# A change to a kernel

A Trainium2 kernel in raw Bass. Each change is traced through the code before it is run; then its result is given, and at the end why.

## The inputs

From the reference program:

~~~python
D_MODEL = 1024
BATCH = 1
SEQ = 1024
DEPTH = 1
GRID_W = 64
CTX_LEN = 256
MIX_W = D_MODEL
GDN_W = MIX_W // 2
GDN_DK = 128
GDN_DV = 128
GDN_HEADS = GDN_W // GDN_DV
SSM_W = MIX_W - GDN_W
SSM_HEADDIM = 64
SSM_HEADS = SSM_W // SSM_HEADDIM
SSM_GROUPS = 2
SSM_STATE = 128
SHORT_CONV = 3
CHUNK = 64
D_FF = ((8 * D_MODEL // 3 + 127) // 128) * 128
FFN_CONV = 3
EPS = 1e-6
GDN_SPLITS = (GDN_HEADS * GDN_DK, GDN_HEADS * GDN_DK, GDN_HEADS * GDN_DV, GDN_W, 2 * GDN_HEADS, 2 * GDN_HEADS)
SSM_SPLITS = (SSM_W, SSM_W, SSM_GROUPS * SSM_STATE, SSM_GROUPS * SSM_STATE, 2 * SSM_HEADS)
IN_DIM = sum(GDN_SPLITS) + sum(SSM_SPLITS)
GDN_CONV_CH = 2 * GDN_HEADS * GDN_DK + GDN_HEADS * GDN_DV
SSM_CONV_CH = SSM_W + 2 * SSM_GROUPS * SSM_STATE
D_RNN = 1024
RNN_BLOCKS = 8
RNN_BLOCK_W = D_RNN // RNN_BLOCKS
CONV_W = 4
LRU_C = 8.0
N_HEADS = 8
QK_NOPE = 128
QK_ROPE = 64
QK_DIM = QK_NOPE + QK_ROPE
V_DIM = 128
Q_LORA = 256
KV_LORA = 256
ROPE_THETA = 10000.0
Q_BLOCK = 128
def setup_inputs(seed=0):
    out = dict(first_inputs(seed))
    for name, value in second_inputs(seed + 1).items():
        if name != "x":
            out[name + "_2"] = value
    return out
def setup_inputs(seed=0):
    import zlib
    import numpy as np
    out = dict(_drawn_inputs(seed))
    spreads = {}
    factors = {'ctx': 3.374,
     'c_ctx': 3.836,
     'gdn_norm_g': 2.763,
     'ssm_conv_b': 3.003,
     'ssm_norm_g': 2.704,
     'ffn_conv_b': 3.46,
     'lru_ba_2': 64.0,
     'lru_bx_2': 38.251,
     'q_norm_g_2': 4.246,
     'kv_norm_g_2': 2.754,
     'qk_norm_q_g_2': 4.05,
     'qk_norm_k_g_2': 4.253,
     'router_bg_2': 18.594,
     'router_be_2': 15.554,
     'conv_b_2': 4.267}
    for name, (base, spread) in spreads.items():
        noise = np.random.default_rng([zlib.crc32(name.encode()), seed]).standard_normal(out[name].shape)
        drawn = base * np.exp(spread * noise) if base else spread * noise
        out[name] = jnp.asarray(drawn.astype(out[name].dtype))
    for name, factor in factors.items():
        out[name] = (out[name] * factor).astype(out[name].dtype)
    return out
~~~

## The kernel

This version passes the check below. Parts that the changes do not touch are left out, as marked.

~~~python
import numpy as np
from contextlib import ExitStack, contextmanager
import concourse.bass as bass
from concourse import mybir
from concourse.alu_op_type import AluOpType as ALU
F32 = mybir.dt.float32
I32 = mybir.dt.int32
U32 = mybir.dt.uint32
ACT = mybir.ActivationFunctionType
AX = mybir.AxisListType
P = 128
BANK = 512
D = 1024
KT = D // P
SEQ, CTX = 1024, 256
NX, NC = SEQ // P, CTX // P
NT = NX + NC
T = SEQ + CTX
EPS = 1e-6
GH, SH, SG = 4, 8, 2
# ... lines 21 to 23 left out
NQKV, NXBC = 12, 8
# ... lines 25 to 27 left out
GRID = 64
# ... lines 29 to 36 left out
_n = 0
# ... lines 38 to 47 left out
_n = 0
# ... lines 49 to 58 left out
class Chain:
    def __init__(self, eng, sem, base=0):
        self.eng, self.sem, self.base, self.n = eng, sem, base, 0
# ... lines 62 to 67 left out
def stage(nc, *names):
    number = next(STAGE_NUMBERS)
    sems = [nc.alloc_semaphore(f"{n}_s{number}") for n in names]
# ... lines 71 to 73 left out
def chunks_of(total, first=0):
    out = [(0, first)] if first else []
    at = first
# ... lines 77 to 80 left out
def load_constants(nc, S, io, tri):
    with stage(nc, "consts_in") as (consts_in,):
        with nc.Block() as block:
            @block.sync
            def _(sp):
# ... lines 86 to 89 left out
                sp.dma_start(S.row[:, :], io["rows"].partition_broadcast(P)).then_inc(consts_in, 16)
                sp.wait_ge(consts_in, 80)
def front(nc, S, io, x_stage, h, high, low, pj):
    GROUP, N_W, N_U, FIRST = BANK, 3, 3, 4
    with ExitStack() as ctx, stage(
# ... lines 95 to 111 left out
        with nc.Block() as block:
            @block.sync
            def _(sp):
                for t in range(NT):
                    src = io["ctx"][t * P:(t + 1) * P, :] if t < NC else io["x"][(t - NC) * P:(t - NC + 1) * P, :]
                    sp.dma_start(rows[:, t, :], src).then_inc(rows_in[t], 16)
# ... lines 118 to 122 left out
                sp.dma_start(pj.raw[:, :, :], io["w_proj"][0]).then_inc(first_in, 16)
                sp.wait_ge(raw_stored, 16)
            @block.tensor
            def _(pe):
# ... lines 127 to 145 left out
                for t in range(NC, NT):
                    pe.wait_ge(rows_in[t], 16)
                    if t - NC >= N_U:
                        pe.wait_ge(raw_taken, t - NC - N_U + 1)
                    turn(t - NC, t).then_inc(raw_turned, 1)
# ... lines 151 to 165 left out
            def _(act):
                c0, e0 = VEC["c"][0], VEC["eps"][0]
                act.wait_ge(cleared, 1)
                nc.scalar.activation(sc[:, :, 0], S.vec[:, c0:c0 + KT], ACT.Silu).then_inc(silu_done, 1)
                nc.scalar.activation(sc[:, :, 1], S.vec[:, c0 + KT:c0 + 2 * KT], ACT.Silu).then_inc(silu_done, 1)
                for t in range(NT):
                    act.wait_ge(rows_in[t], 16)
                    if t >= 2:
                        act.wait_ge(squared, t - 1)
                    nc.scalar.activation(square[:, t % 2, :], rows[:, t, :], ACT.Square, accum_out=ss[:, t:t + 1]).then_inc(squared, 1)
                act.wait_ge(squared, NT)
                nc.scalar.activation(ss[:, :], ss[:, :], ACT.Sqrt, bias=S.vec[:, e0:e0 + 1], scale=1.0 / D).then_inc(rooted, 1)
                act.wait_ge(inverted, 1)
                for t in range(NT):
                    if t >= NC:
                        act.wait_ge(raw_turned, t - NC + 1)
                    nc.scalar.activation(rows[:, t, :], rows[:, t, :], ACT.Copy, scale=ss[:, t:t + 1]).then_inc(scaled, 1)
                    if t == NC:
                        act.wait_ge(raw_taken, NX)
                        act.dma_start(S.xT_dram[:, :, :], x_stage[:, :, CTX:T]).then_inc(raw_stored, 16)
# ... lines 186 to 190 left out
            def _(pool):
# ... lines 192 to 196 left out
                nc.gpsimd.tensor_copy(rounded(pj.high[:, :, :]), pj.raw[:, :, :]).then_inc(w_high_done, 1)
                pool.wait_ge(w_high_done, 2)
                nc.gpsimd.tensor_tensor(rounded(pj.low[:, :, :]), pj.raw[:, :, :], pj.high[:, :, :], ALU.subtract)
# ... lines 200 to 204 left out
            def _(dve):
# ... lines 206 to 208 left out
                for t in range(NC, NT):
                    dve.wait_ge(raw_turned, t - NC + 1)
                    nc.vector.tensor_copy(x_stage[:, :, cols(t)], ps_u[(t - NC) % N_U][:, :, :]).then_inc(raw_taken, 1)
# ... lines 212 to 230 left out
                for t in range(NT):
                    dve.wait_ge(turned, t + 1)
                    which = 1 if t < NC else 0
# ... lines 234 to 240 left out
N_TOK = 14
SLOTS = NT + NC
STEPS = NT
def over(ap, shape):
# ... lines 245 to 265 stand in the diff
        tile = lambda n, w: ctx.enter_context(nc.sbuf_tensor(f"pj_{n}", [P, KT, w], F32))
        self.ws, self.ws_high, self.ws_low = [tile(f"ws_{n}", 32) for n in ("raw", "high", "low")]
        self.raw, self.high, self.low = [tile(f"first_{n}", P) for n in ("raw", "high", "low")]
def projections(nc, S, io, tri, high, low, pj):
    tiles = projection_tiles()
    MODS, M0 = 4 * KT, 2 * KT
    N, RING = len(tiles), 4
    W2 = T + 3
    pads = [1, 2, 2]
    units = [m for m, t in enumerate(tiles) if t.unit]
    turned = [m for m, t in enumerate(tiles) if t.turns]
    stored = [m for m, t in enumerate(tiles) if t.feat is not None]
    convs = [m for m, t in enumerate(tiles) if t.conv is not None]
    with ExitStack() as ctx, stage(
            nc, "w_in0", "w_in1", "high_taken", "w_split", "chunk_done0", "chunk_done1", "chunk_done2", "free0", "free1",
            "free2", "convolved", "activated", "squared", "summed", "norms_taken", "rooted",
            "turn_done", "turn_free", *[f"feat_out{b}" for b in range(RING)], "tok_out0", "tok_out1", "small_turned", "small_taken", "gates_in",
# ... lines 283 to 286 left out
        (convolved, activated, squared, summed, norms_taken, rooted, turn_done, turn_free) = sems[10:18]
        feat_out, tok_out = sems[18:22], sems[22:24]
# ... lines 289 to 291 left out
        bank = lambda n: ctx.enter_context(nc.psum_tensor(f"pj_{n}", [P, BANK], F32))
        raw_w = [pj.raw, tile("w_raw1", [P, KT, P])]
# ... lines 294 to 297 left out
        raw, con = tile("raw", [P, 2, W2]), tile("con", [P, 2, W2])
        act_t = [tile(f"act{b}", [P, T]) for b in range(RING)]
        sq = tile("sq", [P, T])
        tok = [tile(f"tok{b}", [P, NT, P]) for b in range(2)]
        key_norm, key_inverse = tile("key_norm", [P, GH, NT]), tile("key_inverse", [P, GH, NT])
        sm_rows, sm = tile("small_rows", [32, T]), tile("small_tok", [P, NT, 32])
# ... lines 304 to 314 left out
        turns_before = lambda m: sum(len(tiles[n].turns) for n in range(m))
        uses_before = lambda m, c: 1 + sum(1 for n in range(m) for cc, _, _ in tiles[n].chunks if cc == c)
        count = lambda some, m: sum(1 for n in some if n < m)
        slot_uses = lambda m: sum(1 for n in turned if n < m and count(turned, n) % 2 == count(turned, m) % 2)
        slot_stores = lambda m, b: sum(1 for n in stored if n < m and n % RING == b)
        with nc.Block() as block:
            @block.sync
            def _(sp):
# ... lines 323 to 327 left out
                def load(m):
                    if m >= 3:
                        sp.wait_ge(w_split, m - 2)
                    sp.dma_start(raw_w[m % 2][:, :, :], io["w_proj"][m]).then_inc(w_in[m % 2], 16)
                def store(m):
# ... lines 333 to 340 stand in the diff
                        if t.z is not None:
                            sp.dma_start(S.z_dram[:, t.z, :], tok[b][:, NC:NT, :]).then_inc(tok_out[b], 32)
                        else:
                            sp.dma_start(S.tok_dram[:, t.tok, 0:T], tok[b][:, :, :]).then_inc(tok_out[b], 16)
                            sp.dma_start(S.tok_dram[:, t.tok, T:T + CTX], tok[b][:, 0:NC, :]).then_inc(tok_out[b], 16)
                for m in range(1, N):
# ... lines 347 to 353 left out
                    if m == N - 1:
                        sp.wait_ge(record_done, 1)
                        sp.dma_start(S.small_dram[:, 0:NT, :, :], small[:, :, :, :]).then_inc(gates_out, 16)
                        sp.dma_start(S.small_dram[:, NT:SLOTS, :, :], small[:, 0:NC, :, :]).then_inc(gates_out, 16)
                        sp.wait_ge(rows_taken, n_spans)
                        sp.dma_start(S.rows_dram[:, 0:T], rows[:, :]).then_inc(gates_out, 16)
                        sp.dma_start(S.rows_dram[:, T:T + CTX], rows[:, 0:CTX]).then_inc(gates_out, 16)
# ... lines 361 to 364 left out
                for b in range(RING):
                    sp.wait_ge(feat_out[b], 32 * slot_stores(N, b))
# ... lines 367 to 370 left out
            def _(pool):
                for m in range(1, N):
                    (w_high, w_low), w = parts[m % 2], raw_w[m % 2]
                    pool.wait_ge(w_in[m % 2], 16 * ((m + 1) // 2))
                    if m >= 2:
                        pool.wait_ge(chunk_done[2], m)
                        pool.wait_ge(convolved, count(convs, m - 1))
# ... lines 378 to 381 left out
            def _(pe):
# ... lines 383 to 388 left out
                def turn(m, which):
                    t = tiles[m]
                    for u in which:
                        if u >= len(t.turns):
# ... lines 393 to 400 left out
                        for i, a in enumerate(range(*t.turns[u])):
                            last = nc.tensor.transpose(ps_t[n % 2][:, i * P:(i + 1) * P], act_t[m % RING][:, a * P:(a + 1) * P], S.ident)
                        last.then_inc(turn_done, 1)
                def sums(m, part):
                    if m < 0 or not tiles[m].unit:
# ... lines 406 to 412 stand in the diff
                        last.then_inc(summed, 1)
                def decay_work(step):
                    if step == 0:
                        pe.wait_ge(gates_done, 1)
                        for d in range(2):
# ... lines 418 to 421 left out
                    elif 1 <= step <= n_spans:
                        a0, a1 = spans[step - 1]
                        pe.wait_ge(cols_taken, 1)
                        if step >= 3:
                            pe.wait_ge(rows_taken, step - 2)
                        for a in range(a0, a1):
# ... lines 428 to 434 stand in the diff
                        pe.wait_ge(w_split, m)
                    for i, (c, at, n) in enumerate(t.chunks):
                        pe.wait_ge(free[c], uses_before(m, c))
                        last = product(ps[c][:, 0:n], *parts[m % 2], at, n)
                        last.then_inc(chunk_done[c], 1)
                        if i == 0 and m == 0:
                            pe.wait_ge(free[1], 1)
                            pe.wait_ge(free[2], 1)
# ... lines 443 to 449 stand in the diff
                                turn(m - 2, (0, 1))
                        if c == 2:
                            sums(m - 1, 0)
                            if m >= 2:
# ... lines 454 to 458 left out
            def _(act):
                def taken(m, c):
                    act.wait_ge(chunk_done[c], uses_before(m, c) + 1)
                def keep_turned(m, which):
                    t = tiles[m]
                    b = count(turned, m) % 2
                    for u in which:
                        if u >= len(t.turns):
                            continue
                        n, (a0, a1) = turns_before(m) + u, t.turns[u]
# ... lines 469 to 471 left out
                        if t.conv is not None and 2 * GH <= t.conv < NQKV:
                            act.wait_ge(rooted, 1)
                            for i, a in enumerate(range(a0, a1)):
                                last = nc.scalar.activation(tok[b][:, a, :], ps_t[n % 2][:, i * P:(i + 1) * P], ACT.Copy,
                                                            scale=key_norm[:, t.conv - 2 * GH, a:a + 1])
                        else:
                            last = nc.scalar.activation(tok[b][:, a0:a1, :].rearrange("p a c -> p (a c)"), ps_t[n % 2][:, 0:(a1 - a0) * P],
# ... lines 479 to 483 left out
                def gate_activations():
# ... lines 485 to 487 left out
                    nc.scalar.activation(neg_a[:, :, 0:GH], S.row[:, r0:r0 + 8].rearrange("p (d h) -> p d h", d=2), ACT.Exp)
                    nc.scalar.activation(neg_a[:, :, GH:12], S.row[:, r1:r1 + 16].rearrange("p (d h) -> p d h", d=2),
                                         ACT.Exp).then_inc(act_done, 1)
                    for d in range(2):
                        last = nc.scalar.activation(small[:, :, d, C_BETA:C_BETA + GH], sm[:, :, 8 + 4 * d:12 + 4 * d], ACT.Sigmoid)
                    last.then_inc(act_done, 1)
# ... lines 494 to 500 stand in the diff
                    out = act_t[m % RING]
                    if m >= RING:
                        if tiles[m - RING].feat is not None:
                            act.wait_ge(feat_out[m % RING], 32 * slot_stores(m, m % RING))
                        if tiles[m - RING].turns:
                            act.wait_ge(turn_done, turns_before(m - RING + 1))
                    for c, at, n in t.chunks:
                        taken(m, c)
                        if t.z is not None:
                            last = nc.scalar.activation(out[:, at:at + n], ps[c][:, 0:n], ACT.Silu)
                        else:
                            if count(convs, m - 1):
# ... lines 513 to 519 stand in the diff
                            if m >= 2:
                                keep_turned(m - 2, (0, 1))
                        if c == 2 and m >= 2:
                            keep_turned(m - 2, (2,))
                    if m == 1:
# ... lines 525 to 534 left out
                        act.wait_ge(rows_turned, step)
                        nc.scalar.activation(rows[:, a0 * P:a1 * P], ps_b[step % 2][0:24, 0:(a1 - a0) * P], ACT.Copy).then_inc(rows_taken, 1)
                    if t.z is not None:
                        act.wait_ge(free[2], uses_before(m + 1, 2))
                        act.sem_inc(activated, 1)
# ... lines 540 to 553 stand in the diff
            def _(dve):
                link = Chain(dve, chain)
                tt, stt = nc.vector.tensor_tensor, nc.vector.scalar_tensor_tensor
                link(nc.vector.memset(raw[:, :, :], 0.0))
                dve.sem_inc(zeroed, 1)
                def gate_inputs():
                    r0, r1 = ROW["gdn_dt_bias"][0], ROW["ssm_dt_bias"][0]
                    dve.wait_ge(small_taken, 1)
                    for d in range(2):
                        tt(t_["u"][:, :, d, 0:GH], sm[:, :, 4 * d:4 * d + 4], under(S.row[:, r0 + 4 * d:r0 + 4 * d + 4], NT, GH), ALU.add)
                        link(tt(t_["u"][:, :, d, GH:12], sm[:, :, 16 + 8 * d:24 + 8 * d],
                                under(S.row[:, r1 + 8 * d:r1 + 8 * d + 8], NT, SH), ALU.add))
# ... lines 566 to 592 left out
                def norms():
                    dve.wait_ge(summed, U)
                    by_head = lambda first: ps_sum[:, first * NT:(first + GH) * NT].rearrange("p (h t) -> p h t", t=NT)
                    nc.vector.tensor_scalar(S.query_eps[:, :, :].rearrange("p t h -> p h t"), by_head(0)[:, :, NC:NT], EPS, EPS * P,
# ... lines 597 to 604 left out
                def modulate(i):
                    dve.wait_ge(mod_in[i % 2], 16 * (i // 2 + 1))
                    if i == 0:
                        dve.wait_ge(c_ready, 1)
                    link(tt(w_mod[i % 2][:, :], w_mod[i % 2][:, :], c_row[:, :], ALU.mult))
# ... lines 610 to 625 stand in the diff
                        gates()
                    if m == NORMS:
                        norms()
                    if m == DECAYS:
                        decay_columns()
# ... lines 631 to 652 left out
class DirectionSems:
    def __init__(self, sems):
        self.feat_in, self.rows_in, self.tok_in = sems[0:3], sems[3:5], sems[5:7]
        (self.masked, self.decay_done, self.pool_done, self.prods_done, self.raw_copied, self.bc_copied, self.mixed_done, self.ant_done,
         self.p_done, self.pm_done, self.xx_done, self.x_done, self.xt0_done, self.ks_done, self.r_done, self.y_done, self.y_copied,
         self.z_done, self.z_copied, self.v_done, self.vnew_done, self.new_done, self.state_done, self.qs_taken, self.out_ready,
         self.out_taken, self.yx_ready, self.yx_taken, self.off_ready, self.off_taken, self.hx_ready, self.step_done, self.kept_s,
         self.kept_h) = sems[7:]
class DirectionBuffers:
    def __init__(self, tile, d):
        self.feat = [tile(f"feat{j}{d}", N_FEAT * P) for j in range(3)]
        self.nums = [tile(f"nums{j}{d}", NSMALL) for j in range(3)]
        self.tok = [tile(f"tokp{j}{d}", N_TOK * P) for j in range(2)]
        self.DT = [tile(f"DT{d}{j}", 12 * P) for j in range(2)]
        self.QKT = [tile(f"QKT{d}{j}", GW) for j in range(2)]
        self.ANT = [tile(f"ANT{d}{j}", GW) for j in range(2)]
        self.BC, self.WT = tile(f"BC{d}", SG * P), tile(f"WT{d}", 2 * GW)
        self.XX, self.Pm = tile(f"XX{d}", 2 * GH * SP), tile(f"Pm{d}", GH * SP)
        self.X, self.XT = self.XX[:, 0:GH * SP], self.XX[:, GH * SP:2 * GH * SP]
        self.vnew, self.xde = tile(f"vnew{d}", GW), tile(f"xde{d}", GW)
        self.S, self.H = tile(f"S{d}", GW), tile(f"H{d}", GW)
        self.keptS, self.keptH = tile(f"keptS{d}", GW), tile(f"keptH{d}", GW)
        self.Z = tile(f"Z{d}", GW)
# ... lines 676 to 678 left out
def recurrences(nc, S, acc):
    names = DIRECTION_SEMS
    with ExitStack() as ctx, stage(nc, *[f"{n}_{d}" for d in range(2) for n in names], "chain", "zeroed",
# ... lines 682 to 688 left out
        bank = [[ctx.enter_context(nc.psum_tensor(f"bk{d}{n}", [P, BANK], F32)) for n in "abcd"] for d in range(2)]
# ... lines 690 to 692 left out
        gate_slot = lambda n: NC + GATED_EARLY[n]
# ... lines 694 to 700 left out
        heads = lambda ap: ap.rearrange("p (h c) -> p h c", c=P)
        h64 = lambda ap: ap.rearrange("p (h c) -> p h c", c=SP)
        feat = lambda s, d, n: buf[d].feat[s % 3][:, n * P:(n + 1) * P]
# ... lines 704 to 735 left out
        def load_features(eng, s, d):
            eng.dma_start(heads(buf[d].feat[s % 3][:, :])[:, feats(s), :],
                          S.feat_dram[:, feats(s), cols(s, d)]).then_inc(sem[d].feat_in[s % 3], 16)
# ... lines 739 to 742 left out
        with nc.Block() as block:
            @block.sync
            def _(sp):
                def gate_loads(n):
# ... lines 747 to 749 left out
                    sp.dma_start(heads(gate_z[b]), S.z_dram[:, :, t * P:(t + 1) * P]).then_inc(g_in[b], 16)
                    sp.dma_start(heads(gate_x[b]), S.tok_dram[:, 2 * GH:3 * GH, (NC + t) * P:(NC + t + 1) * P]).then_inc(g_in[b], 16)
# ... lines 752 to 956 left out
            def _(act):
# ... lines 958 to 965 left out
                def raw(s, d):
# ... lines 967 to 972 left out
                def group_raw(s, d):
# ... lines 974 to 978 left out
                    copy(buf[d].BC[:, :], bank[d][1][:, 0:SG * P]).then_inc(sem[d].bc_copied, 1)
# ... lines 980 to 988 left out
                def gate_roots(n):
                    act.wait_ge(y_gated, n + 1)
                    act.wait_ge(o_squared, n + 1)
                    nc.scalar.activation(gate_sq[n % 2], row_y(n), ACT.Square, accum_out=ss_of(n, 4, 1)).then_inc(y_squared, 1)
# ... lines 993 to 1028 left out
            def _(pool):
# ... lines 1030 to 1044 left out
                def mixed(s, d):
# ... lines 1046 to 1058 left out
                    mul(heads(QKT[:, :]), heads(QKT[:, :]), over(num(s, d, C_NBETA, 4), [P, 4, P])).then_inc(sem[d].mixed_done, 1)
                def right_sides(s, d):
# ... lines 1061 to 1063 left out
                    mul(heads(k_tok(s, d)), heads(k_tok(s, d)), over(num(s, d, C_EDB, 4), [P, 4, P])).then_inc(sem[d].pool_done, 1)
# ... lines 1065 to 1068 left out
                def kept_state(s, d):
# ... lines 1070 to 1072 left out
                    mul(heads(B.keptS[:, :]), heads(B.S[:, :]), over(ec(s, d, 12, 4), [P, 4, P])).then_inc(sem[d].kept_s, 1)
# ... lines 1074 to 1078 left out
                def gate_weighted(n):
                    pool.wait_ge(g_in[n % 2], 32 * (n // 2 + 1))
                    mul(h64(gate_x[n % 2]), h64(gate_x[n % 2]), over(S.row[:, d0:d0 + 8], [P, 8, SP])).then_inc(g_weighted, 1)
                def gate_scaled(n):
                    pool.wait_ge(g_inverted, n + 1)
                    pool.wait_ge(o_gated, n + 1)
                    mul(heads(row_o(n)), heads(row_o(n)), over(ss_of(n, 0, 4), [P, 4, P])).then_inc(g_scaled, 1)
# ... lines 1086 to 1305 left out
class Source:
    def __init__(self, high, x, low):
        self.high, self.x, self.low = high, x, low
    def part(self, first, n):
        return Source(self.high[:, 0:n, :], self.x[:, first:first + n, :], self.low[:, first:first + n, :])
def high_parts(nc, act, src, high_done):
    for k in range(src.x.shape[1]):
        nc.scalar.activation(rounded(src.high[:, k, :]), src.x[:, k, :], ACT.Copy).then_inc(high_done, 1)
def low_parts(nc, dve, src, high_done, low_done):
    for k in range(src.x.shape[1]):
        dve.wait_ge(high_done, k + 1)
        nc.vector.tensor_tensor(rounded(src.low[:, k, :]), src.x[:, k, :], src.high[:, k, :], ALU.subtract).then_inc(low_done, 1)
def mix_out(nc, S, io, acc, mix, h, w_first, ff_parts, xT, spare, stream, ps_ff):
    FIRST = SEQ // (2 * P)
    with ExitStack() as ctx, stage(nc, "in0", "in1", "w_in0", "w_in1", "w_high_done", "w_split", "x_weighted", "y_gated", "o_gated", "summed",
# ... lines 1321 to 1331 left out
        raw = [spare[:, 2 + b, :].rearrange("p (k c) -> p k c", c=P) for b in range(2)]
        ff_raw = [spare[:, b, :].rearrange("p (k c) -> p k c", c=P) for b in range(2)]
        middle = lambda c: slice(1, 3) if c == 0 else slice(0, 4, 3)
        part = lambda ap, c: ap.rearrange("p (a c) -> p a c", c=2 * P)[:, middle(c), :]
        pieces = lambda ap: ap.rearrange("p (a c) -> p a c", c=2 * P)
        TURNED = sorted(GATED_EARLY) + [t for t in range(NX) if t not in GATED_EARLY]
# ... lines 1338 to 1342 left out
        sq, y_rows = sqr, [y_row, acc_sq]
# ... lines 1344 to 1348 left out
        heads = lambda ap: ap.rearrange("p (h c) -> p h c", c=P)
# ... lines 1350 to 1353 left out
        with nc.Block() as block:
            @block.sync
            def _(sp):
                def gates(j):
# ... lines 1358 to 1361 left out
                    sp.dma_start(xs[b].rearrange("p (n c) -> p n c", c=P),
                                 S.tok_dram[:, 2 * GH:3 * GH, (NC + t) * P:(NC + t + 1) * P]).then_inc(loaded[b], 16)
                def weights(m):
                    if m >= 2:
                        sp.wait_ge(w_split, m - 1)
                    sp.dma_start(raw[m % 2][:, :, :], feature_tiles(io["w_out"])[:, :, m * P:(m + 1) * P]).then_inc(w_in[m % 2], 16)
# ... lines 1368 to 1403 left out
            def _(pool):
                mul = lambda out, a, b: nc.gpsimd.tensor_tensor(out, a, b, ALU.mult)
                def weighted(j):
                    pool.wait_ge(loaded[j % 2], 32 * (j // 2 + 1))
                    mul(h64(xs[j % 2]), h64(xs[j % 2]), over(S.row[:, d0:d0 + 8], [P, 8, SP])).then_inc(x_weighted, 1)
# ... lines 1409 to 1417 left out
                for c in range(2):
                    for m in range(1, KT):
                        pool.wait_ge(squared, c * KT + m + 1)
# ... lines 1421 to 1497 left out
            def _(act):
                def squares(j):
# ... lines 1500 to 1504 left out
                    nc.scalar.activation(z[j % 2][:, GW:2 * GW], xs[j % 2], ACT.Square, accum_out=ss[:, j % 2, 4:5]).then_inc(summed, 1)
                def roots(j):
                    act.wait_ge(summed, j + 1)
                    for n in range(GH):
                        nc.scalar.activation(ss[:, j % 2, n:n + 1], ss[:, j % 2, n:n + 1], ACT.Sqrt,
                                             bias=S.query_eps[:, TURNED[FIRST + j], n:n + 1], scale=1.0 / P)
# ... lines 1511 to 1518 left out
                def weight_high(m):
                    act.wait_ge(w_in[m % 2], 16 * (m // 2 + 1))
                    nc.scalar.activation(rounded(w[m][0][:, :, :]), raw[m % 2][:, :, :], ACT.Copy).then_inc(w_high_done, 1)
                def square(i):
                    c, m = i // KT, i % KT
                    act.wait_ge(added, i + 1)
                    if m == 0:
                        if c:
                            act.wait_ge(token_sums, 1)
                        nc.scalar.activation(pieces(acc_sq[:, :]), part(xT[:, m, :], c), ACT.Square).then_inc(squared, 1)
                    else:
                        if i >= 2 and m >= 2 or c:
                            act.wait_ge(collected, c * (KT - 1) + m - 1)
                        nc.scalar.activation(pieces(sqr[:, :]), part(xT[:, m, :], c), ACT.Square).then_inc(squared, 1)
# ... lines 1533 to 1535 left out
                def norm_high(c, k):
                    act.wait_ge(t_done, c * KT + k + 1)
                    nc.scalar.activation(rounded(part(h.high[:, k, :], c)), part(h.x[:, k, :], c), ACT.Identity, bias=shift(k)).then_inc(h_high, 1)
# ... lines 1539 to 1561 left out
            def _(dve):
# ... lines 1563 to 1583 left out
                def weight_low(m):
                    dve.wait_ge(w_high_done, m + 1)
                    tt(rounded(w[m][1][:, :, :]), raw[m % 2][:, :, :], w[m][0][:, :, :], ALU.subtract).then_inc(w_split, 1)
# ... lines 1587 to 1643 left out
class Tables:
    def __init__(self, at, first):
        row = lambda n, i: at(f"tables_{n}", [P, SEQ], first + i * SEQ * 4)
        self.rot, self.kr, self.factor = row("rot", 0), row("kr", 1), row("factor", 2)
        self.tok = at("tables_tok", [P, 2 * NX], first + 3 * SEQ * 4)
def feed_forward(nc, S, io, parts, h, hidden, gu, xT, u, spare, stream, ps, tables, w_head, place):
    GATED, sets = 2 * FT, 4
    PARTS = [(0, 8), (8, 7), (15, 7)]
    N = GATED + len(PARTS) * KT
# ... lines 1653 to 1663 left out
        (first, n), m = PARTS[(t - GATED) // KT], (t - GATED) % KT
        return feature_tiles(io["ffn_w_down"][first * P:(first + n) * P, :])[:, :, m * P:(m + 1) * P], n
    with ExitStack() as ctx, stage(nc, "w_in0", "w_in1", "high_taken", "w_split", "tile_done", "free0", "free1", "free2", "free3", "convolved", "activated", "zeroed", "slot_read", "hid_high", "hid_low", "x_in",
# ... lines 1667 to 1678 left out
        raw = [as_weights(spare[:, 1 + b, :]) for b in range(2)]
# ... lines 1680 to 1684 left out
        con = spare[:, 0, :].rearrange("p (r c) -> p r c", c=GRID)
        squares = [gu[:, 8 + i, :] for i in range(4)]
        sums = [gu[:, 12, :], gu[:, 13, :]]
        rot, kr, factor, tok = tables.rot, tables.kr, tables.factor, tables.tok
        ang, k, z, ints = gu[:, 18, :], gu[:, 19, :], gu[:, 21, :], gu[:, 20, :].bitcast(I32)
        lat, sq = spare, place
# ... lines 1691 to 1697 left out
        with nc.Block() as block:
# ... lines 1699 to 1714 left out
            def _(pool):
                def collect(m):
                    for i in range(2):
                        pool.wait_ge(squared, 2 * m + i + 1)
# ... lines 1719 to 1733 left out
                nc.gpsimd.tensor_tensor(sq[:, 1, :], sq[:, 1, :], sq[:, 2, :], ALU.add).then_inc(keys_joined, 1)
            @block.tensor
            def _(pe):
# ... lines 1737 to 1743 left out
                for t in range(N):
                    n = weights(t)[1]
                    part = (t - GATED) // KT
                    src = h if t < GATED else hidden.part(*PARTS[part])
# ... lines 1748 to 1838 left out
            def _(act):
# ... lines 1840 to 1850 left out
                for f in range(FT + 1):
                    if f >= 1:
                        act.wait_ge(convolved, f)
                        nc.scalar.activation(con[:, :, :], con[:, :, :], ACT.Silu, bias=S.vec[:, cb + f - 1:cb + f]).then_inc(activated, 1)
# ... lines 1855 to 1863 left out
                def u_part(m):
                    act.wait_ge(u_formed, m + 1)
                    act.wait_ge(x_out[m], 16)
                    act.wait_ge(squared, 2 * m + 2)
                    nc.scalar.activation(rounded(u.high[:, m, :]), u.x[:, m, :], ACT.Copy).then_inc(u_high, 1)
                for m in range(KT):
# ... lines 1870 to 1873 left out
                    nc.scalar.activation(squares[2 * (m % 2)], xT[:, m, :], ACT.Square).then_inc(squared, 1)
                    nc.scalar.activation(squares[2 * (m % 2) + 1], xT[:, m, :], ACT.Square, scale=S.vec[:, fg + m:fg + m + 1]).then_inc(squared, 1)
                    u_part(m)
                def latent(i):
                    act.wait_ge(tile_done, N + i + 1)
                    rows, out = ROPE if i == 0 else P, lat_ps[i % 2]
                    nc.scalar.activation(halves(sq[0:rows, i, :]), out[0:rows, :, :], ACT.Square).then_inc(lat_squared, 1)
# ... lines 1881 to 1900 left out
            def _(dve):
# ... lines 1902 to 1909 left out
                for f in range(FT):
# ... lines 1911 to 1913 left out
                    for tap in range(9):
# ... lines 1915 to 1920 left out
                        else:
                            stt(con[:, :, :], shifted, weight, con[:, :, :], ALU.mult, ALU.add).then_inc(convolved, 1)
# ... lines 1923 to 2006 left out
def mla_heads(nc, S, io, lat, u, tables, qk, oT, w_head):
    scale, UPH = float(QK) ** -0.5, len(HEAD_UNITS)
    units = [(h, b) for h in range(NH) for b in BLOCK_ORDER]
    rot, kr, tok = tables.rot, tables.kr, tables.tok
    U = len(units)
    with ExitStack() as ctx, stage(
# ... lines 2013 to 2024 left out
        sq = tile("sq", [P, 3, SEQ])
# ... lines 2026 to 2033 left out
        with nc.Block() as block:
# ... lines 2035 to 2041 left out
            def _(pe):
# ... lines 2043 to 2067 left out
                def sums(h, i, first):
                    if i == 0:
                        pe.wait_ge(joined, h + 1)
                    else:
                        pe.wait_ge(squared, 3 * (h + 1))
# ... lines 2073 to 2077 left out
                def scores(u):
                    h, b = units[u]
                    if u % NX == 0:
                        pe.wait_ge(head_ready, h + 1)
                        pe.wait_ge(squared, 3 * (h + 1))
# ... lines 2083 to 2136 left out
            def _(act):
                def head_unit(h, j):
                    kind, c = HEAD_UNITS[j]
                    n = UPH * h + j
                    src = pj[n % 2]
                    if kind in ("q", "k"):
# ... lines 2143 to 2147 left out
                        if c == 1:
                            act.wait_ge(free[n % 2], n // 2 + 1)
                            act.sem_inc(squared, 1)
                    elif kind == "q_rope":
                        act.wait_ge(unit_done, n + 1)
                        nc.scalar.activation(sq[0:ROPE, 1, half(c)], src[0:ROPE, :], ACT.Square).then_inc(rope_squared, 1)
                        if c == 1:
                            act.wait_ge(rope_squared, 2 * (h + 1))
                            act.sem_inc(squared, 1)
# ... lines 2157 to 2186 left out
            def _(pool):
# ... lines 2188 to 2193 left out
                for h in range(NH):
                    for k in (range(2) if h == 1 else range(h, h + 1) if h else ()):
                        scale_u(k)
                    pool.wait_ge(squared, 3 * h + 2)
                    nc.gpsimd.tensor_tensor(sq[0:ROPE, 0, :], sq[0:ROPE, 0, :], sq[0:ROPE, 1, :], ALU.add).then_inc(joined, 1)
            @block.vector
            def _(dve):
# ... lines 2201 to 2204 left out
                def head_unit(h, j):
                    kind, c = HEAD_UNITS[j]
                    n = UPH * h + j
                    src, done = pj[n % 2], free[n % 2]
# ... lines 2209 to 2264 left out
def branch(nc, S, io, u, o, merged, merged_parts, xr, xr_parts, temps, xT, spare, stream, w0):
    w_in2 = feature_tiles(io["w_in_2"])
    G, X, Y, R, W = 0, 2 * KT, 3 * KT, 4 * KT, 6 * KT
    N = 7 * KT
# ... lines 2269 to 2287 left out
    with ExitStack() as ctx, stage(nc, "w_in0", "w_in1", "high_taken", "w_split", "tile_done", "free0", "free1", "o_high_done", "o_low_done",
# ... lines 2289 to 2298 left out
        raw = [spare[:, 1 + b, :].rearrange("p (k c) -> p k c", c=P) for b in range(2)]
# ... lines 2300 to 2303 left out
        ps = [ctx.enter_context(nc.psum_tensor(f"ps_br{b}", [P, 2, BANK], F32)) for b in range(2)]
        ps_lru = ctx.enter_context(nc.psum_tensor("ps_lru", [P, 2, 2 * BANK], F32))
        r, g, a, e2 = [lambda b, i=i: temps[:, 4 * b + i, :] for i in range(4)]
        row = [spare[:, 0, :], spare[:, 3, :]]
# ... lines 2308 to 2317 left out
        with nc.Block() as block:
# ... lines 2319 to 2356 left out
            def _(pe):
# ... lines 2358 to 2422 left out
                for c in range(2):
                    tiles = range(c * NX // 2, (c + 1) * NX // 2)
# ... lines 2425 to 2430 left out
            def _(act):
                def unit(n):
# ... lines 2433 to 2491 left out
            def _(dve):
                tt, stt, ts = nc.vector.tensor_tensor, nc.vector.scalar_tensor_tensor, nc.vector.tensor_scalar
                link = Chain(dve, chain)
                def convolve(m):
                    dve.wait_ge(tile_done, X + m + 1)
                    tap = lambda j: S.vec[:, cw + j * KT + m:cw + j * KT + m + 1]
                    out, src = xr[:, m, :], whole(ps[m % 2][:, :, :])
# ... lines 2499 to 2504 left out
                def unit(n):
# ... lines 2506 to 2577 left out
PAIRS = 48
# ... lines 2579 to 2583 left out
QUARTERS = 4
SEGMENT = D // QUARTERS
SQUARE = P // QUARTERS
def experts(nc, S, io, xT, spare, w0, third):
    E, J, W13 = NE, EPG, KT * 2 * DE
    with ExitStack() as ctx, stage(
# ... lines 2590 to 2606 left out
        ids, table, tok = tile("ids", [P, 2 * NX], I32), tile("table", [P, PAIRS], I32), tile("tok", [P, QUARTERS, PAIRS], U32)
# ... lines 2608 to 2628 left out
        rank, whole, past, first, high = [tile(n, [P, 2 * NX]) for n in ("rank", "whole", "past", "first", "high")]
# ... lines 2630 to 2642 left out
        both, before = rt("both", [P, NX, E]), rt("cum", [P, NX + 1, E])
# ... lines 2644 to 2660 left out
        unit = lambda n: io["exp_w"][n * P:(n + 1) * P, :]
        expert_of = lambda b, a: 4 * (b // 3) + 2 * (b % 3) + a
        with nc.Block() as block:
# ... lines 2664 to 2760 left out
                    nc.tensor.matmul(ps_rank[:, :, :], S.mat[:, MAT["before"], :], both[:, :, :], start=True, stop=False)
# ... lines 2762 to 2866 left out
            def _(dve):
# ... lines 2868 to 3009 left out
                for t in range(NX):
                    dve.wait_ge(tile_in[t], 48)
                    row = h_back[:, t * D:(t + 1) * D]
                    link(stt(row, y_back[t][:, 0:D], gates[:, t:t + 1], row, ALU.mult, ALU.add))
                    stt(row, y_back[t][:, D:2 * D], gates[:, NX + t:NX + t + 1], row, ALU.mult, ALU.add).then_inc(added, 1)
def build_program(nc, io):
    with ExitStack() as ctx:
        dram = lambda n, shape: nc.dram_tensor(n, shape, F32, kind="Internal").ap()
        tile = lambda n, shape, dt=F32: ctx.enter_context(nc.sbuf_tensor(n, shape, dt))
        S = Shared()
        S.mat, S.vec, S.row = tile("mat", [P, NMAT, P]), tile("vec", [P, NVEC]), tile("row", [P, NROW])
        S.lvl = tile("lvl", [P, 2 * LEVELS + 1, SP])
        S.mod, S.fac, S.first_norm = tile("mod", [P, 2, 48]), tile("fac", [P, 3, KT]), tile("first_norm", [P, NX])
        S.query_eps = S.mod[:, 1, 2 * KT:6 * KT].rearrange("p (t h) -> p t h", h=GH)
        S.xT_dram = dram("xT_scratch", (P, KT, SEQ))
        S.z_dram = dram("z_scratch", (P, 2 * GH, SEQ))
        S.feat_dram = dram("feat_scratch", (P, N_FEAT, SLOTS * P))
        S.tok_dram = dram("tok_scratch", (P, N_TOK, SLOTS * P))
        S.small_dram = dram("small_scratch", (P, SLOTS, 2, NSMALL))
        S.rows_dram = dram("rows_scratch", (24, SLOTS * P))
        S.xn_dram = dram("xn_scratch", (SEQ, D))
        S.h_dram = dram("h_scratch", (SEQ, D))
        S.y_dram = dram("y_scratch", (2 * SEQ, D))
        S.ident, S.ones = S.mat[:, MAT["ident"], :], S.mat[:, MAT["ones"], :]
# ... lines 3034 to 3044 left out
        chunks = chunks_of(SEQ)
# ... lines 3046 to 3110 left out
def _layout(a):
# ... lines 3112 to 3134 left out
    for n, (at, w) in VEC.items():
        vecs[:, at:at + w] = vec[n]
    row = {n: f(n).reshape(-1) for n in ("gdn_dt_bias", "ssm_dt_bias", "gdn_A_log", "ssm_A_log", "ssm_D")}
# ... lines 3138 to 3143 left out
    for n, (at, w) in ROW.items():
# ... lines 3145 to 3158 left out
    heads = []
# ... lines 3160 to 3171 left out
def kernel(**inputs):
# ... lines 3173 to 3176 left out
    io = {n[3:-5]: nc.dram_tensor(n, v.shape, mybir.dt.from_np(v.dtype), kind="ExternalInput").ap()
          for n, v in arrays.items()}
    io["out"] = nc.dram_tensor("out_0_dram", (SEQ, D), F32, kind="ExternalOutput").ap()
# ... lines 3180 to 3182 left out
~~~

## The check

Each version is built for the chip and then run in the instruction-level simulator with its race detector on. The run must end, and the outputs must be finite and agree with the reference within bounds. A version can fail by a data race, a semaphore race, a deadlock, NaN or inf, wrong values, a read of memory that it has not written, or a refusal by the build. The simulator fills memory that was never written with NaN and refuses most reads of bytes that still belong to an earlier tile.

## Change 1, to the kernel above

~~~diff
--- before.py
+++ after.py
@@ -245,21 +245,22 @@
     return ap.unsqueeze(2).to_broadcast(shape)
 def under(ap, n, m):
     return ap.unsqueeze(1).to_broadcast([P, n, m])
+WHOLE = [(0, 0, CTX), (1, CTX, BANK), (2, CTX + BANK, BANK)]
 class ProjectionTile:
-    def __init__(self, conv=None, feat=None, tok=None, unit=False, z=None):
-        self.conv, self.feat, self.tok, self.unit, self.z = conv, feat, tok, unit, z
-        self.chunks = [(0, 0, CTX), (1, CTX, BANK), (2, CTX + BANK, BANK)] if z is None else [(1, CTX, BANK), (2, CTX + BANK, BANK)]
-        first = 0 if z is None else NC
-        self.turns = [(a, min(a + 4, NT)) for a in range(first, NT, 4)] if tok is not None or z is not None else []
+    def __init__(self, conv=None, feat=None, tok=None, unit=False, z=None, context=True):
+        self.conv, self.feat, self.tok, self.unit, self.z, self.context = conv, feat, tok, unit, z, context
+        self.chunks = WHOLE if context else WHOLE[1:]
+        self.first = 0 if context else NC
+        self.turns = [(a, min(a + 4, NT)) for a in range(self.first, NT, 4)] if tok is not None or z is not None else []
 def projection_tiles():
     heads = range(GH)
-    q = [ProjectionTile(conv=h, feat=h, unit=True) for h in heads]
+    q = [ProjectionTile(conv=h, feat=h, unit=True, context=False) for h in heads]
     k = [ProjectionTile(conv=GH + h, feat=GH + h, tok=h, unit=True) for h in heads]
     v = [ProjectionTile(conv=2 * GH + h, tok=GH + h) for h in heads]
     x = [ProjectionTile(conv=NQKV + h, tok=2 * GH + h) for h in heads]
     b = [ProjectionTile(conv=NQKV + 4 + g, feat=8 + g, tok=12 + g) for g in range(SG)]
-    c = [ProjectionTile(conv=NQKV + 6 + g, feat=10 + g) for g in range(SG)]
-    z = [ProjectionTile(z=m) for m in range(2 * GH)]
+    c = [ProjectionTile(conv=NQKV + 6 + g, feat=10 + g, context=False) for g in range(SG)]
+    z = [ProjectionTile(z=m, context=False) for m in range(2 * GH)]
     return [t for pair in zip(q + k, z) for t in pair] + v + x + b + c
 class FirstWeights:
     def __init__(self, ctx, nc):
@@ -333,8 +334,11 @@
                     t, src = tiles[m], act_t[m % RING]
                     if t.feat is not None:
                         sp.wait_ge(activated, m + 1)
-                        sp.dma_start(S.feat_dram[:, t.feat, 0:T], src[:, :]).then_inc(feat_out[m % RING], 16)
-                        sp.dma_start(S.feat_dram[:, t.feat, T:T + CTX], src[:, 0:CTX]).then_inc(feat_out[m % RING], 16)
+                        if t.context:
+                            sp.dma_start(S.feat_dram[:, t.feat, 0:T], src[:, :]).then_inc(feat_out[m % RING], 16)
+                            sp.dma_start(S.feat_dram[:, t.feat, T:T + CTX], src[:, 0:CTX]).then_inc(feat_out[m % RING], 16)
+                        else:
+                            sp.dma_start(S.feat_dram[:, t.feat, CTX:T], src[:, CTX:T]).then_inc(feat_out[m % RING], 32)
                     if t.turns:
                         b = count(turned, m) % 2
                         sp.wait_ge(turn_free, turns_before(m + 1))
@@ -406,7 +410,8 @@
                         return
                     u = count(units, m)
                     pe.wait_ge(squared, u + 1)
-                    for a in range(part * NT // 2, (part + 1) * NT // 2):
+                    middle = (tiles[m].first + NT) // 2
+                    for a in range(*((tiles[m].first, middle), (middle, NT))[part]):
                         last = nc.tensor.matmul(ps_sum[:, u * NT + a:u * NT + a + 1], sq[:, a * P:(a + 1) * P], S.ones[:, 0:1],
                                                 start=True, stop=True)
                     if part == 1:
@@ -428,7 +433,7 @@
                             last = nc.tensor.transpose(ps_b[step % 2][0:24, (a - a0) * P:(a - a0 + 1) * P],
                                                        g_cum[:, a, :, :].rearrange("p d h -> p (d h)"), S.ident)
                         last.then_inc(rows_turned, 1)
-                for c, at, n in tiles[0].chunks:
+                for c, at, n in WHOLE:
                     product(ps[c][0:32, 0:n], ws_high, ws_low, at, n).then_inc(chunk_done[c], 1)
                 for m, t in enumerate(tiles):
                     if m >= 1:
@@ -443,7 +448,7 @@
                             for a in range(NT):
                                 last = nc.tensor.transpose(ps_t[0][:, a * 32:(a + 1) * 32], sm_rows[:, a * P:(a + 1) * P], S.ident[0:32, 0:32])
                             last.then_inc(small_turned, 1)
-                        if c == 0:
+                        if i == 0 and t.z is None:
                             sums(m - 2, 1)
                         if c == 1:
                             if m >= 2:
@@ -494,7 +499,7 @@
                 act.wait_ge(zeroed, 1)
                 act.wait_ge(c_in, 16)
                 nc.scalar.activation(c_row[:, :], c_row[:, :], ACT.Silu).then_inc(c_ready, 1)
-                for c, at, n in tiles[0].chunks:
+                for c, at, n in WHOLE:
                     act.wait_ge(chunk_done[c], 1)
                     nc.scalar.activation(sm_rows[:, at:at + n], ps[c][0:32, 0:n], ACT.Copy).then_inc(free[c], 1)
                 for m, t in enumerate(tiles):
@@ -513,7 +518,7 @@
                                 act.wait_ge(convolved, count(convs, m - 1))
                             last = nc.scalar.activation(raw[:, m % 2, at + pads[c]:at + pads[c] + n], ps[c][:, 0:n], ACT.Copy)
                         last.then_inc(free[c], 1)
-                        if m == 0 and c == 0:
+                        if m == 0 and c == 1:
                             act.wait_ge(small_turned, 1)
                             nc.scalar.activation(sm[:, :, :].rearrange("p t c -> p (t c)"), ps_t[0][:, 0:NT * 32], ACT.Copy).then_inc(small_taken, 1)
                         if c == 1:
@@ -540,14 +545,15 @@
                         continue
                     act.wait_ge(convolved, count(convs, m + 1))
                     bias = 0.0 if t.conv < NQKV else S.vec[:, VEC["ssm_conv_b"][0] + t.conv - NQKV:VEC["ssm_conv_b"][0] + t.conv - NQKV + 1]
-                    nc.scalar.activation(out[:, 0:CTX], con[:, m % 2, 1:1 + CTX], ACT.Silu, bias=bias)
+                    if t.context:
+                        nc.scalar.activation(out[:, 0:CTX], con[:, m % 2, 1:1 + CTX], ACT.Silu, bias=bias)
                     nc.scalar.activation(out[:, CTX:T], con[:, m % 2, CTX + 2:T + 2], ACT.Silu, bias=bias).then_inc(activated, 1)
                     if t.unit:
                         u = count(units, m)
                         act.wait_ge(activated, m + 1)
                         if u >= 1:
                             act.wait_ge(summed, u)
-                        nc.scalar.activation(sq[:, :], out[:, :], ACT.Square).then_inc(squared, 1)
+                        nc.scalar.activation(sq[:, t.first * P:T], out[:, t.first * P:T], ACT.Square).then_inc(squared, 1)
                 for m in (N - 2, N - 1):
                     keep_turned(m, (0, 1, 2))
             @block.vector
@@ -610,16 +616,17 @@
                     nc.vector.reduce_sum(S.mod[:, 0, M0 + i:M0 + i + 1], w_mod[i % 2][:, :], AX.X).then_inc(mod_used, 1)
                 for m, t in enumerate(tiles):
                     if t.conv is not None:
-                        for c in range(3):
+                        for c, _at, _n in t.chunks:
                             dve.wait_ge(free[c], uses_before(m + 1, c))
                         if m >= 2:
                             dve.wait_ge(activated, m - 1)
                         at, n = (VEC["gdn_conv_w"][0] + t.conv, NQKV) if t.conv < NQKV else (VEC["ssm_conv_w"][0] + t.conv - NQKV, NXBC)
                         tap = lambda j: S.vec[:, at + j * n:at + j * n + 1]
-                        row, out = raw[:, m % 2, :], con[:, m % 2, 1:W2 - 1]
-                        link(nc.vector.tensor_scalar(out, row[:, 1:W2 - 1], tap(1), None, ALU.mult))
-                        link(stt(out, row[:, 0:W2 - 2], tap(0), out, ALU.mult, ALU.add))
-                        stt(out, row[:, 2:W2], tap(2), out, ALU.mult, ALU.add).then_inc(convolved, 1)
+                        a = 1 if t.context else CTX + 2
+                        row, out = raw[:, m % 2, :], con[:, m % 2, a:W2 - 1]
+                        link(nc.vector.tensor_scalar(out, row[:, a:W2 - 1], tap(1), None, ALU.mult))
+                        link(stt(out, row[:, a - 1:W2 - 2], tap(0), out, ALU.mult, ALU.add))
+                        stt(out, row[:, a + 1:W2], tap(2), out, ALU.mult, ALU.add).then_inc(convolved, 1)
                     if m == 0:
                         gate_inputs()
                     if m == 2:
~~~

### Trace

1. The hunks, in order.
 - `WHOLE` and `ProjectionTile.context`/`first`: q, c and z tiles get chunks 1 and 2 only, with `first = NC = 2`.
 - `store`: a q or c tile sends one DMA of columns 256:1280 with an increment of 32 on `feat_out`.
 - `sums`: the loop bounds over `sq` and the `ps_sum` columns follow `first`.
 - PE small product: it loops over `WHOLE`.
 - PE condition for `sums(m - 2, 1)`: `i == 0 and t.z is None`.
 - ACT small copies: they loop over `WHOLE`, and the `small_turned` wait moves to `c == 1`.
 - ACT silu and square: the context part is skipped and `sq` is written from `t.first * P`.
 - DVE convolution: the waits follow `t.chunks`, and the start column is `a`.

2. Tile order. `zip(q + k, z)` puts q0..q3 at m = 0, 2, 4, 6, k at 8..14, z at the odd m up to 15, v at 16..19, x at 20..23, b at 24, 25 and c at 26, 27. So N = 28. The first tile with chunk 0 is m = 8.

3. Does the chunk-0 handshake still count right? The small product increments `chunk_done[0]` to 1, and ACT increments `free[0]` to 1. At m = 8, `uses_before(8, 0)` is 1 + 0 = 1, so PE waits for `free[0]` >= 1 and raises `chunk_done[0]` to 2. ACT's `taken(8, 0)` waits for 2. At m = 10 the PE wait is 2, and ACT's copy for m = 8 supplied the second increment. At m = 25, chunk 0 has been used by 4 k, 4 v, 4 x and b0, giving 14; the increments are the same 1 + 13. Every tile still uses chunks 1 and 2, so Pool's `chunk_done[2], m` keeps its meaning. All of these waits are met.

4. Small transposes. At m = 0 the loop starts with c = 1: PE waits `free[1]` >= 1, runs the product, then waits `free[1]` and `free[2]` >= 1 and transposes all of `sm_rows`. The former wait on `free[0]` at this point is gone. Is columns 0:256 of `sm_rows` written by then? ACT issues the three copies in the order of `WHOLE`, chunk 0 first, each incrementing at completion. The Trainium skill's PSUM page says the ScalarE queue is strict FIFO; `free[2]` comes from the third copy, two behind the chunk-0 copy. The passing kernel signals several ACT writes by the last one throughout, as in `last.then_inc(act_done, 1)`. That orders the read.

5. Could moving `act.wait_ge(small_turned, 1)` to c = 1 deadlock? ACT at m = 0 takes chunk 1 when `chunk_done[1]` = 2, copies it, and waits. PE has passed that product and needs only `free[1]` and `free[2]` >= 1, already given, to transpose and signal. No cycle. `ps_t[0]` is next a turn target for z0, at m = 3 after chunk 1, where PE has waited for `free[1]` >= `uses_before(3, 1)` = 4. The fourth increment is ACT's copy for tile 2, issued behind the copy out of `ps_t[0]`, so the bank is not overwritten early.

6. DVE geometry. W2 = 1283. Chunk 0 lands at 1:257 of `raw`, and chunks 1 and 2 at 258:770 and 770:1282. With context, a = 1 gives the former slices. Without it a = 258: output 258:1282, taps from 258:1282, 257:1281 and 259:1283, each 1024 wide. Positions 257 and 1282 are never written by ACT and keep the zero of the memset. ACT reads `con` at CTX + 2 : T + 2 = 258:1282, exactly what was written. The free waits cover both written chunks. For m = 2, `uses_before(3, 1)` is 4: small, q0, z0, q1.

7. Can `con` or `raw` be overwritten too soon? `activated, m - 1` before the convolution and `convolved, count(convs, m - 1)` before the raw copy are unchanged. Each tile with a convolution still gives one increment of each kind, since the skipped silu was the one without an increment. Position 257 is written by no tile, so a later switch from q to k in the same slot leaves the padding intact. This suspicion closes.

8. Sums. For q0, ACT writes `sq` 256:1280. `middle` = (2 + 10) // 2 = 6, so part 0 covers a = 2..5 and part 1 covers 6..9. For k, `middle` = 5: 0..4, then 5..9, as before. Part 0 runs in tile m + 1 at c = 2, and part 1 in tile m + 2 at i = 0. At m = 2 this runs `sums(0, 1)` after chunk 1. At m = 16 (v0) it runs `sums(14, 1)`, the eighth increment of `summed`. For m = 17 tile 15 is not a unit, so it returns. Former code reached the same tiles through c = 0.

9. Is there a cycle between `squared` and `summed`? ACT's square of q1 (u = 1) waits for `summed` >= 1, which PE gives in tile 2 after chunk 1, once `squared` = 1 from ACT's tile 0. The next PE chunk waits on `free[2]` from tile 1, also behind ACT. Nothing in that path waits for q1's square. No cycle appears.

10. `ps_sum` columns 0 and 1 of each q unit are now unwritten. The printed reader takes `by_head(0)[:, :, NC:NT]`, columns 2..9 only. Keys, units 4..7, write all ten. The remaining lines of `norms` are left out; `key_norm` has GH heads and needs only keys.

11. `act_t` and its store. q0's slot holds valid data only in 256:1280, and the DMA reads just that, after `activated` >= 1. Source and destination are both [128, 1024]. The increment of 32 equals the two former increments. The DMA skill page says a larger multiple of 16 has its excess added by the sequencer, so 16 need not mean landed, but 32 cannot be reached without every engine's count. Waits use `32 * slot_stores`: k0 at m = 8 waits on slot 0 for 64, supplied by q0 and q2. At the end each slot's total matches too.

12. `S.feat_dram` rows 0..3 and 10..11 are now unwritten in 0:256 and 1280:1536. Who reads them? `load_features` takes `feats(s)` at `cols(s, d)`. The feature range depends on the step, and k with b occupy contiguous rows 4..9, so a narrower context load is expressible. The definition and the context-step consumers of q and C are left out. If they took all 12 rows, a NaN read would follow. No printed line does so.

13. Weighing. Counts, slices and handshakes close with numbers. The riskiest new access is the feature load over context columns, closed only as far as the step-dependent `feats(s)` shows. Next is the small transpose without its own `free[0]` wait, closed by ACT order and `free[2]`. The forecast is a pass, with the remaining doubt on the unseen range.

Verdict before the run: it passes the check (chance of passing: 84 in 100).

### Result

The version passed the check. It also gave the right result on a Trainium2 chip.

## Why change 1 passed

A near version deadlocked:

~~~text
DeadlockException: Deadlock detected!
simulate(): machine quiescent with 40 timeline(s) still parked — deadlock:
  core 0 I-1529: parked on SemWait { wait: SyncWait { sync_type: semaphore, id: 107, ant_name: Some("free0_s2"), wait_mode: sem_ge_imm, wait_value: Some(1), wait_reg: None }, receive_overhead_ns: 29 }
  core 0 I-1546: parked on DeviceA
~~~

From that version to this one:

~~~diff
--- before.py
+++ after.py
@@ -246,8 +246,9 @@
 def under(ap, n, m):
     return ap.unsqueeze(1).to_broadcast([P, n, m])
+WHOLE = [(0, 0, CTX), (1, CTX, BANK), (2, CTX + BANK, BANK)]
 class ProjectionTile:
     def __init__(self, conv=None, feat=None, tok=None, unit=False, z=None, context=True):
         self.conv, self.feat, self.tok, self.unit, self.z, self.context = conv, feat, tok, unit, z, context
-        self.chunks = [(0, 0, CTX), (1, CTX, BANK), (2, CTX + BANK, BANK)] if context else [(1, CTX, BANK), (2, CTX + BANK, BANK)]
+        self.chunks = WHOLE if context else WHOLE[1:]
         self.first = 0 if context else NC
         self.turns = [(a, min(a + 4, NT)) for a in range(self.first, NT, 4)] if tok is not None or z is not None else []
@@ -433,5 +434,5 @@
                                                        g_cum[:, a, :, :].rearrange("p d h -> p (d h)"), S.ident)
                         last.then_inc(rows_turned, 1)
-                for c, at, n in tiles[0].chunks:
+                for c, at, n in WHOLE:
                     product(ps[c][0:32, 0:n], ws_high, ws_low, at, n).then_inc(chunk_done[c], 1)
                 for m, t in enumerate(tiles):
@@ -499,5 +500,5 @@
                 act.wait_ge(c_in, 16)
                 nc.scalar.activation(c_row[:, :], c_row[:, :], ACT.Silu).then_inc(c_ready, 1)
-                for c, at, n in tiles[0].chunks:
+                for c, at, n in WHOLE:
                     act.wait_ge(chunk_done[c], 1)
                     nc.scalar.activation(sm_rows[:, at:at + n], ps[c][0:32, 0:n], ACT.Copy).then_inc(free[c], 1)
~~~

The riskiest point is the small projection, which shares the banks and the `free` counts with the tiles. `uses_before` starts at 1, and that 1 stands for the small product. Tile 0 is q0, now `context=False`, so its chunks are only 1 and 2. `for c, at, n in WHOLE:` on PE and on ACT keeps all three small products and copies. ACT's first copy therefore still gives `free[0]` its first increment and fills columns 0:256 of `sm_rows`.

The near version looped over `tiles[0].chunks`. Nothing then incremented `free[0]` before the first context tile, k0 at m = 8. There PE runs `pe.wait_ge(free[c], uses_before(m, c))` with 1 + 0 = 1, while ACT's next increment needs the product behind that wait. The message shows a park on `free0_s2` with value 1. It names no engine, but the DVE's first wait on `free[0]` asks for 2, so PE at m = 8 is the likely waiter.

The rule comes from the code: the base count of 1 needs a real increment for every chunk. The same loops also feed the small transposes, which read all ten token tiles of `sm_rows`. The near version would have left the first two unwritten there; its message does not report that.

The trace in hindsight. The forecast was right. Step 3 decided it: it counts the small product's increment of `free[0]` as the 1 in `uses_before(8, 0)`, which is the increment the near version lost. Step 4 adds the copy that fills `sm_rows`. Step 12 rested on left-out lines: the definition of `feats(s)` and the consumers of q and C in context steps were not printed, so the narrower load was a guess. Step 10 also left part of `norms` open. The passing simulator run shows that no unwritten bytes caused a failure there, and the chip run gave the right result; neither prints which rows `feats(s)` selects.

To carry over. When a tile list's first entry loses a chunk, check every other loop that borrowed that entry's chunk list, and check that each base count in a wait formula still has an instruction that makes the increment.
